# A change to a kernel

A Trainium2 kernel in raw Bass. Each change is traced through the code before it is run; then its result is given, and at the end why.

## The inputs

From the reference program:

~~~python
D_MODEL = 2048
BATCH = 1
SEQ = 512
DEPTH = 1
D_M = D_MODEL
N_M_HEADS = 8
M_V_DIM = D_M // N_M_HEADS
M_QK_DIM = M_V_DIM // 2
D_QK = N_M_HEADS * M_QK_DIM
D_G = D_MODEL
N_G_HEADS = 8
G_DIM = D_G // N_G_HEADS
D_MIX = D_M + D_G
CHUNK = 128
CONV_W = 4
EPS = 1e-6
COL_SIZES = (D_QK, D_QK, D_M, D_M, D_M, N_M_HEADS, N_M_HEADS, D_G, D_G, D_G)
D_IN = sum(COL_SIZES)
_first_inputs = first_inputs
_narrow_inputs = first_inputs
DEPTH_2 = 2
N_META = 16
D_MIX_2 = D_MODEL
CONV_W_2 = D_MIX_2 // 4
CONV_K = 31
HEAD_DIM = 64
N_HEADS = (D_MIX_2 // 2) // HEAD_DIM
N_KV = 4
GROUP = N_HEADS // N_KV
ATT_W = N_HEADS * HEAD_DIM
KV_W = N_KV * HEAD_DIM
WINDOW = 128
BLOCK = 128
ROT_DIM = HEAD_DIM // 4
ROPE_THETA = 500000.0
LRU_W = D_MIX_2 // 4
LRU_HEADS = 8
LRU_HEAD_DIM = LRU_W // LRU_HEADS
LRU_CONV_K = 4
LRU_C = 8.0
IN_WIDTHS = (CONV_W_2, CONV_W_2, CONV_W_2,
             ATT_W, KV_W, KV_W, ATT_W,
             LRU_W, LRU_W)
IN_TOTAL = sum(IN_WIDTHS)
LN_EPS = 1e-5
def setup_inputs(seed=0):
    out = dict(first_inputs(seed))
    for name, value in second_inputs(seed + 1).items():
        if name != "x":
            out[name + "_2"] = value
    return out
def setup_inputs(seed=0):
    import zlib
    import numpy as np
    out = dict(_drawn_inputs(seed))
    spreads = {}
    factors = {'ln_in_g_2': 2.855,
     'conv_dw_b_2': 8.0,
     'conv_ln_g_2': 52.567,
     'conv_ln_b_2': 53.044,
     'conv_pw_b_2': 38.531,
     'attn_sinks_2': 47.819,
     'lru_conv_b_2': 7.919,
     'lru_ba_2': 196.26,
     'lru_bx_2': 64.0,
     'ln_in_b_2': 3.76}
    for name, (base, spread) in spreads.items():
        noise = np.random.default_rng([zlib.crc32(name.encode()), seed]).standard_normal(out[name].shape)
        drawn = base * np.exp(spread * noise) if base else spread * noise
        out[name] = __import__('jax').numpy.asarray(drawn.astype(out[name].dtype))
    for name, factor in factors.items():
        out[name] = (out[name] * factor).astype(out[name].dtype)
    return out
~~~

## The kernel

This version passes the check below. Parts that the changes do not touch are left out, as marked.

~~~python
from contextlib import ExitStack
import numpy as np
import concourse.bass as bass
from concourse import mybir
F32 = mybir.dt.float32
F32R = mybir.dt.float32r
ACT = mybir.ActivationFunctionType
ALU = mybir.AluOpType
AX = mybir.AxisListType
ds = bass.ds
P = 128
D = 2048
KT = D // P
# ... lines 14 to 26 left out
L = NM + S
LH = L // 2
LAYERS = 2
CW = D // 4
CT = CW // P
# ... lines 32 to 34 left out
GROUP = 4
NH = NKV * GROUP
BLK = 128
LN_EPS = 1e-5
ALPHA = (2.0 * LAYERS) ** 0.25
RTAPS = 4
# ... lines 41 to 52 left out
U_LAYER = U_OUT_G + 8
N_LAYER = 29
O_K, O_V, O_GRP, O_CG, O_PW, O_OUT = 0, 1, 2, 18, 20, 21
Y_ATT, Y_LRU, Y_CONV = 0, 8, 12
K_IDENT, K_ONES, K_TRI, K_ROT = 0, P, 2 * P, 3 * P
K_MASK0 = 4 * P
K_MASK = K_MASK0 + NM + BLK
K_CAUS = K_MASK + NM + 2 * BLK
K_COS = K_CAUS + NM
K_SIN = K_COS + L
K_ALL = K_SIN + L
PR_NORM, PR_CONVW, PR_CONVB, PR_MNORM, PR_FINAL = 0, 16, 80, 96, 112
# ... lines 65 to 72 stand in the diff
def program(nc, a, out):
    consts = a["shape_constants"]
    x_t = nc.dram_tensor("x_feature_major", (P, KT, S), F32, kind="Internal").ap()
    x_res = nc.dram_tensor("residual_stream", (P, KT, L), F32, kind="Internal").ap()
    gate_rows = nc.dram_tensor("gate_rows", (H, 2, S), F32, kind="Internal").ap()
    w_in = a["w_in"].rearrange("(k p) n -> p k n", p=P)
    w_out = a["w_out"].rearrange("(k p) n -> p k n", p=P)
    w_in2 = a["w_in_2"].rearrange("l (k p) n -> p (l k) n", p=P)
    w_out2 = a["w_out_2"].rearrange("l (k p) n -> p (l k) n", p=P)
    w_pw = a["conv_pw_w_2"].rearrange("l (k p) n -> p (l k) n", p=P)
    x_nat = a["x"].rearrange("o (i p) d -> p (o i) d", p=P)
    out_nat = out.rearrange("o (i p) d -> p (o i) d", p=P)
    with ExitStack() as ctx:
        base = (nc.sbuf_base + 31) // 32 * 32
        limit = nc.sbuf_top
        class Region:
            def __init__(self, at):
                self.at = at
            def take(self, name, shape, dt=F32):
# ... lines 92 to 94 left out
                t = nc.alloc_sbuf_tensor_at(name, shape, dt, offset=self.at)
                self.at += (size + 31) // 32 * 32
                assert self.at <= limit, (name, self.at - limit)
                return t
        r0 = Region(base)
        ps = ctx.enter_context(nc.psum_tensor("ps", [P, 8, 512], F32))
        xh = r0.take("x_high", [P, KT, L], F32R)
        xl = r0.take("x_low", [P, KT, L], F32R)
        wh = r0.take("w_high", [P, 4, 4, 256], F32R)
        wl = r0.take("w_low", [P, 4, 4, 256], F32R)
        raw = r0.take("w_raw", [P, 4, 4, 256])
        ident = r0.take("ident", [P, P])
        ones = r0.take("ones", [P, P])
        tri_at = r0.at
        tri = r0.take("tri", [P, P])
        par = r0.take("par", [P, 2, P])
        pl = nc.alloc_sbuf_tensor_at("par_layer", [P, 2, P], F32, offset=r0.at - 2 * P * 4)
        small = r0.take("small", [P, 64])
        at = r0.take("a_t", [P, ST, H])
        big = r0.at
        r1 = Region(big)
        yg = r1.take("y_g", [P, KT, S])
        ym_at = r1.at
        ym = r1.take("y_m", [P, KT, S])
        acc = nc.alloc_sbuf_tensor_at("acc", [P, KT, S], F32, offset=ym_at)
        work = r1.at
        xs = nc.alloc_sbuf_tensor_at("x_scaled", [P, ST, D], F32, offset=big)
        xn = nc.alloc_sbuf_tensor_at("x_natural", [P, ST, D], F32, offset=ym_at)
        rp = Region(work)
        stage = rp.take("x_stage", [P, 4, S])
        prow = rp.take("par_rows", [P, 2, P])
        ra = Region(ym_at)
# ... lines 127 to 137 left out
        assert ra.at <= work
# ... lines 139 to 152 left out
        pj_at = rc.at
        pj = rc.take("p_tiles", [P, 5 * 256])
        sq = nc.alloc_sbuf_tensor_at("square", [P, 2, S], F32, offset=pj_at)
        rd = nc.alloc_sbuf_tensor_at("recip_bc", [P, S], F32, offset=rc.at)
# ... lines 157 to 162 left out
        res = r2.take("residual", [P, KT, L])
        y2_at = r2.at
        y2 = r2.take("y_layer", [P, KT, L])
        work2 = r2.at
        rr = Region(big)
        krw = nc.alloc_sbuf_tensor_at("k_raw", [P, 2, L], F32, offset=big)
# ... lines 169 to 174 left out
        shape_at = rr.at
# ... lines 176 to 183 left out
        assert rr.at <= y2_at, rr.at - y2_at
        chi = nc.alloc_sbuf_tensor_at("c_high", [P, CT, L], F32R, offset=big)
        clo = nc.alloc_sbuf_tensor_at("c_low", [P, CT, L], F32R, offset=big + CT * L * 4)
        cgt = nc.alloc_sbuf_tensor_at("c_gate_silu", [P, CT, L], F32, offset=big + 2 * CT * L * 4)
        prow2 = nc.alloc_sbuf_tensor_at("par_rows_layer", [P, 2, P], F32, offset=work2)
# ... lines 189 to 195 left out
        rx = rw.take("rx_raw", [P, RTAPS + L])
        cacc = rw.take("c_partial", [P, L])
        wa = nc.alloc_sbuf_tensor_at("w_a_diag", [P, P], F32, offset=tri_at)
        wx = rw.take("w_x_diag", [P, P])
        half = (4 * (NM + 2 * BLK) + NM) * 4
        assert 2 * L * 4 <= half
        rcv = nc.alloc_sbuf_tensor_at("r_conv", [P, L], F32, offset=work2)
        rga = nc.alloc_sbuf_tensor_at("r_gate_a", [P, L], F32, offset=work2 + L * 4)
        rgx = nc.alloc_sbuf_tensor_at("r_gate_x", [P, L], F32, offset=work2 + half)
        rth = nc.alloc_sbuf_tensor_at("r_tanh", [P, L], F32, offset=work2 + half + L * 4)
        rgs = t1
        rn = Region(ro.at)
        mnat = nc.alloc_sbuf_tensor_at("meta_natural", [NM, D], F32, offset=rn.at)
        lrb = rn.take("norm_scale_bc", [P, L])
# ... lines 210 to 215 left out
        ssum = rn.take("rms_square_sum", [P, L])
        csq = nc.alloc_sbuf_tensor_at("c_square", [P, CT, L], F32, offset=big + 3 * CT * L * 4)
        outn = nc.alloc_sbuf_tensor_at("out_natural", [P, 4, ST, D // 4], F32, offset=big)
# ... lines 219 to 226 left out
        xh_done = sem("xh_done")
# ... lines 228 to 244 left out
        acc_in, tmp_used, meta_in, meta_tr, meta_ok = (
            sem("acc_in"), sem("tmp_used"), sem("meta_in"), sem("meta_tr"), sem("meta_ok"))
        ln_local, ln_mean, mu_ok, ln_m2, ln_mm, ln_rt, ln_sub, ln_t, y_full = (
            sem("ln_local"), sem("ln_mean"), sem("mu_ok"), sem("ln_m2"), sem("ln_mm"), sem("ln_rt"), sem("ln_sub"),
            sem("ln_t"), sem("y_full"))
# ... lines 250 to 257 left out
        c_taken, rw_in, r_conved, r_mm, r_act, r_act2, r_w, r_sqrt, lru_done, pads_ok = (
            sem("c_taken"), sem("rw_in"), sem("r_conved"), sem("r_mm"), sem("r_act"), sem("r_act2"), sem("r_w"), sem("r_sqrt"),
            sem("lru_done"), sem("pads_ok"))
# ... lines 261 to 271 left out
        plr = lambda c, n: pl[:, c // P, c % P:c % P + n]
        plc = lambda c: pl[:, c // P, c % P:c % P + 1]
# ... lines 274 to 276 left out
        def _(sp):
# ... lines 278 to 303 left out
            with sp.Fori(0, LAYERS) as l:
# ... lines 305 to 320 left out
                load(U + O_PW, lambda j, r: w_pw[:, ds(CT * l + r.start, 2), j * P:(j + 1) * P], wide=P)
                with sp.Fori(0, 8) as d:
                    load(U + O_OUT + d, lambda j, r: w_out2[:, ds(KT * l + (4 * j + CT) % KT + r.start, r.stop - r.start),
# ... lines 324 to 330 left out
        def _(pool):
# ... lines 332 to 353 left out
            pool.wait_ge(gr_stored, 16)
            pool.wait_ge(yg_done, H)
            with pool.Fori(0, H) as h:
                pool.wait_ge(h_ready, h)
                pool.dma_start(bc[:], gate_rows[ds(h, 1)].squeeze(0).partition_broadcast(P)).then_inc(bc_in, 16)
            pool.wait_ge(x_ready, 2 * KT)
            for i in range(4):
                pool.wait_ge(x_stored[i], 16 * KT // 4)
            pool.dma_start(acc[:], x_t).then_inc(acc_in, 16)
            pool.dma_start(mnat[:], a["meta_tokens_2"]).then_inc(meta_in, 16)
            def norm(n):
# ... lines 365 to 373 stand in the diff
                        w = a[name].rearrange("l h i j -> i (l h) j")
                        for o in range(2):
                            pool.dma_start(m[o * HD:(o + 1) * HD, o * HD:(o + 1) * HD].unsqueeze(1),
                                           w[:, ds(8 * l + 2 * g + o, 1), :]).then_inc(rw_in, 16)
                    G = NKV * l + g
                    A = NH * l + GROUP * g
                    W3 = NM + 2 * BLK
                    ct = y2[:, ds(Y_CONV + g, 1), :].squeeze(1)
                    def normed(i):
                        pool.drain()
                        pool.wait_ge(att_sum, A + i + 1)
# ... lines 385 to 391 left out
                    def taps(a0, a1):
                        for j in range(a0, a1):
                            wj = pl[:, 0, ds(CT * j + g, 1)].broadcast_to([P, L])
# ... lines 395 to 400 left out
                                ins = pool.tensor_tensor(ct, ct, t1[:], ALU.add)
                        return ins
                    pool.drain()
                    pool.wait_ge(res_out, 16 * l + 16)
                    pool.wait_ge(evac, 2 * (U_LAYER + N_LAYER * l + O_GRP + 4 * g + 1) + 2)
                    pool.tensor_tensor(cra[:, TAPS - 1:], cra[:, TAPS - 1:], agt[:, 0, :], ALU.mult).then_inc(c_gated, 1)
                    normed(0)
                    taps(0, 3)
                    normed(1)
                    taps(3, 6)
                    normed(2)
# ... lines 412 to 418 stand in the diff
                wc = slice(m * P, (m + 1) * P)
                pe.matmul(dst, wh[:, j, kt, wc], xh[:, k, tok], start=first, stop=False)
                pe.matmul(dst, wh[:, j, kt, wc], xl[:, k, tok], start=False, stop=False)
                return pe.matmul(dst, wl[:, j, kt, wc], xh[:, k, tok], start=False, stop=last)
            def three_t(dst, k, tok, j, kt, first, last):
                pe.matmul(dst, xh[:, k, tok], wh[:, j, kt, :], start=first, stop=False)
                pe.matmul(dst, xl[:, k, tok], wh[:, j, kt, :], start=False, stop=False)
                return pe.matmul(dst, xh[:, k, tok], wl[:, j, kt, :], start=False, stop=last)
            def begin(U, m):
                if not (isinstance(U, int) and U == 0):
                    pe.wait_ge(evac, 2 * U + m - 1)
# ... lines 430 to 550 left out
                last = pe.transpose(ps[:, 5, d * NM:(d + 1) * NM], mnat[:, d * P:(d + 1) * P], ident[0:NM, 0:NM])
            last.then_inc(meta_tr, 1)
            with pe.Fori(0, 8) as d:
                unit(U_OUT_G + d, 2 * KT)
            def sum_features(src, n, bank):
                for d in range(n):
                    for q in range(2):
                        last = pe.matmul(ps[:, bank + q, 0:LH], ones[:], src(d)[:, q * LH:(q + 1) * LH],
                                         start=(d == 0), stop=(d == n - 1))
                return last
            def norm(n):
                pe.wait_ge(ln_local, n + 1)
# ... lines 563 to 571 stand in the diff
                pe.wait_ge(pl_in, 16 * 12 * (l + 1))
                pe.transpose(ps[:, 4, 0:P], prow2[:, 0, :], ident[:])
                pe.transpose(ps[:, 5, 0:ROWS_L2], prow2[0:ROWS_L2, 1, :], ident[0:ROWS_L2, 0:ROWS_L2]).then_inc(pl_tr, 1)
                unit_tokens(U + O_V, fill, 0, [
                    [(ps[:, i // 2, i % 2 * 256:(i % 2 + 1) * 256], NM + i * P) for i in range(ST)],
                    [(ps[:, 2, 0:256], 0)]])
                with pe.Fori(0, NKV) as g:
                    V = U + O_GRP + 4 * g
                    G = NKV * l + g
                    A = NH * l + GROUP * g
                    def rotate(t):
                        if t == 0:
# ... lines 584 to 655 left out
                    def recur(t):
# ... lines 657 to 662 left out
                        for q in range(2):
                            last = pe.matmul(ps[:, 4 + q, 0:LH], (wa, wx)[t][:], rcv[:, q * LH:(q + 1) * LH],
                                             start=True, stop=True)
                        last.then_inc(r_mm, 1)
                    def behind(first):
                        def hook(n):
                            n += first
# ... lines 670 to 685 left out
                def c_mean():
# ... lines 687 to 689 left out
                    sum_features(lambda d: y2[:, Y_CONV + d, :], CT, 4).then_inc(cn_mean, 1)
                def c_var():
                    pe.wait_ge(cn_sq, CT * (l + 1))
                    sum_features(lambda d: csq[:, d, :], CT, 6).then_inc(cn_mm, 1)
                unit(U + O_CG, fill, wide=True, hook=lambda n: c_mean() if n == 6 else None)
                unit(U + O_CG + 1, fill, wide=True, hook=lambda n: c_var() if n == 0 else None)
                pe.wait_ge(c_ready, CT * (l + 1))
                pe.wait_ge(cn_rt, l + 1)
                pe.wait_ge(evac, 2 * (U + O_PW))
                for t in range(CT):
                    pe.wait_ge(lo_ready, 4 * (U + O_PW) + t + 1)
                    for k in range(CT):
                        for q in range(2):
                            tok = slice(q * LH, (q + 1) * LH)
                            dst = ps[:, 2 * t + q, 0:LH]
                            first = pe.matmul(dst, wh[:, t, k, 0:P], chi[:, k, tok], start=(k == 0), stop=False)
                            if t == k == q == 0:
                                first.then_inc(pass0_done, 1)
                            pe.matmul(dst, wh[:, t, k, 0:P], clo[:, k, tok], start=False, stop=False)
                            last = pe.matmul(dst, wl[:, t, k, 0:P], chi[:, k, tok], start=False, stop=(k == CT - 1))
# ... lines 710 to 716 stand in the diff
                    pe.wait_ge(y_full, LAYERS * KT + d + 1)
                    if k == 0 and q >= 2:
                        pe.wait_ge(fin_act, 2 * q - 2)
                        pe.wait_ge(fin_dve, 2 * q - 2)
                    for i in range(ST):
                        last = pe.transpose(ps[:, 4 * (q % 2) + i, k * P:(k + 1) * P], y2[:, d, NM + i * P:NM + (i + 1) * P], ident[:])
                last.then_inc(fin_tr, 1)
        @block.scalar
        def _(act):
            def high(U, j):
                act.wait_ge(raw_full[j], 32 * U + 32)
                if not (isinstance(U, int) and U == 0):
                    act.wait_ge(piece_used, 4 * U - 3 + j)
                act.activation(wh[:, j], raw[:, j], ACT.Copy).then_inc(hi_ready, 1)
# ... lines 731 to 735 left out
            def take(U, m, dst, src, fn=ACT.Copy, **kw):
# ... lines 737 to 742 left out
            act.sem_inc(x_ss, 1)
            for j in range(4):
                high(0, j)
            act.wait_ge(par_tr, 1)
            act.activation(par[:, 0, :], ps[:, 0, 0:P], ACT.Copy)
            act.activation(par[:, 1, 0:ROWS1], ps[:, 1, 0:ROWS1], ACT.Copy).then_inc(par_ok, 1)
            act.wait_ge(x_var, 1)
            act.activation(small[:, 8:12], small[:, 4:8], ACT.Sqrt).then_inc(x_sd, 1)
            for d in range(KT):
# ... lines 752 to 754 left out
                act.activation(stage[:, d % 4, :], ps[:, 4 + d % 4, :], ACT.Copy).then_inc(tr_raw_free, 1)
            act.drain()
            for d in range(KT):
                act.wait_ge(tr_sc, d + 1)
                act.activation(xh[:, d, 0:S], ps[:, 4 + d % 4, :], ACT.Copy, scale=par[:, 0, PR_NORM + d:PR_NORM + d + 1])\
                   .then_inc(xh_done, 1)
            take(0, 0, li[:], ps[0:H, 0, :], ACT.Identity, bias=small[0:H, 60:61])
            for j in range(4):
                high(1, j)
            take(0, 1, xf[:], ps[0:H, 1, :], ACT.Identity, bias=small[0:H, 61:62])
# ... lines 765 to 769 left out
            act.activation(wst[:].rearrange("p h t -> p (h t)"), ps[:, 4:6, :].rearrange("p a n -> p (a n)"), ACT.Copy)\
               .then_inc(wst_ok, 1)
            act.wait_ge(rs_mm, 1)
            act.activation(rsb[:].rearrange("p h t -> p (h t)"), ps[:, 6:8, :].rearrange("p a n -> p (a n)"), ACT.Copy)\
# ... lines 774 to 776 left out
            with act.Fori(0, H) as h:
                U = U_SGU + 3 * h
                act.wait_ge(vn_ready, h)
                for m in range(2):
                    take(U, m, vg[:, 2 * m:2 * m + 2, :], ps[:, m, :].rearrange("p (a n) -> p a n", a=2), ACT.Gelu_apprx_tanh)
                    if m == 0:
                        for j in range(4):
                            high(U + 1, j)
                act.wait_ge(a_var, h + 1)
                act.activation(small[:, 52:56], small[:, 48:52], ACT.Sqrt).then_inc(a_sd, 1)
                act.wait_ge(ug_used, h)
                for m in range(2):
                    take(U + 1, m, ug[:, m, :], ps[:, m, :], ACT.Gelu_apprx_tanh)
                    if m == 0:
                        for j in range(4):
                            high(U + 2, j)
                act.wait_ge(yg_done, h)
                for m in range(2):
                    take(U + 2, m, zg[:, m, :], ps[:, m, :], ACT.Silu)
                    if m == 0:
                        for j in range(4):
                            high(U + 3, j)
            act.wait_ge(at_tr, 1)
            act.activation(at[:].rearrange("p i h -> p (i h)"), ps[:, 6, 0:ST * H], ACT.Copy).then_inc(at_ok, 1)
            act.wait_ge(yg_done, H)
            act.drain()
            with act.Fori(0, H) as h:
                U = U_MLSTM + 4 * h
                def silu(t, n, col):
                    act.wait_ge(cq_done, 2 * h + n)
                    act.activation(t[:], t[:], ACT.Silu, bias=par[:, 0, ds(col + h, 1)]).then_inc(qk_ready, 1)
# ... lines 808 to 810 left out
                for j in range(4):
                    high(U + 1, j)
# ... lines 813 to 820 left out
                for j in range(4):
                    high(U + 2, j)
                take(U + 1, 1, vv[:, 2:4, :], ps[:, 1, :].rearrange("p (a n) -> p a n", a=2))
                take(U + 2, 0, og[:, 0, :], ps[:, 0, :], ACT.Sigmoid)
                high(U + 3, 0)
                act.wait_ge(pv_m, h + 1)
                act.activation(rd[:], ps[:, 6, :], ACT.Abs).then_inc(den_abs, 1)
                for j in range(1, 4):
                    high(U + 3, j)
                act.wait_ge(h_ready, h + 1)
                act.activation(sq[:], ym[:, ds(2 * h, 2), :], ACT.Square).then_inc(sq_ready, 1)
                take(U + 2, 1, og[:, 1, :], ps[:, 1, :], ACT.Sigmoid)
# ... lines 833 to 835 left out
                act.activation(rd[:], ps[:, 7, :], ACT.Sqrt, scale=1.0 / DV, bias=small[:, 62:63]).then_inc(rms_rt, 1)
                for j in range(4):
                    high(U + 4, j)
                act.wait_ge(zz_used, 2 * h + 1)
                take(U + 3, 1, zz[:], ps[:, 1, :], ACT.Silu)
            def fill_piece(j, src, wide):
                for k in (4 * j, 4 * j + 2):
                    act.activation(xh[:, k:k + 2, 0:wide], src[:, k:k + 2, 0:wide], ACT.Copy).then_inc(xh_done, 2)
# ... lines 844 to 847 left out
            for half_, U0 in ((0, U_OUT_M), (1, U_OUT_G)):
                with act.Fori(0, 7) as d:
                    for m in range(2):
                        act.wait_ge(tmp_used, 16 * half_ + 2 * d + m + 1)
                        take(U0 + d, m, tmp[:, m, :], ps[:, m, :])
                        if m == 0:
                            for j in range(4):
                                high(U0 + d + 1, j)
                act.wait_ge(tmp_used, 16 * half_ + 15)
                take(U0 + 7, 0, tmp[:, 0, :], ps[:, 0, :])
                if half_ == 0:
                    for j in range(4):
                        high(U_OUT_G, j)
                        fill_piece(j, yg, S)
                act.wait_ge(tmp_used, 16 * half_ + 16)
                take(U0 + 7, 1, tmp[:, 1, :], ps[:, 1, :])
                if half_ == 0:
                    act.wait_ge(meta_tr, 1)
                    act.wait_ge(x_ready, 3 * KT)
# ... lines 867 to 895 stand in the diff
                    act.dma_start(prow2[row % P:row % P + n, row // P, :], v[ds(l, 1)].squeeze(0)).then_inc(pl_in, 16)
                    row += n
                act.dma_start(small[:, 0:NH], a["attn_sinks_2"][ds(l, 1)].squeeze(0).partition_broadcast(P)).then_inc(sink_in, 16)
                for m in range(2):
                    take(U + O_K, m, two(krw[:, m, :]), halves(2 * m))
                    if m == 0:
                        for j in range(4):
                            high(U + O_V, j)
                act.wait_ge(pl_tr, l + 1)
                act.activation(pl[:, 0, :], ps[:, 4, 0:P], ACT.Copy)
                act.activation(pl[:, 1, 0:ROWS_L2], ps[:, 5, 0:ROWS_L2], ACT.Copy).then_inc(pl_ok, 1)
                act.drain()
                act.activation(small[:, 41:45], plr(PL_LAM, CT), ACT.Abs)
# ... lines 909 to 911 left out
                for j in range(4):
                    high(U + O_V + 1, j)
# ... lines 914 to 916 left out
                act.wait_ge(pads_ok, 1)
                with act.Fori(0, NKV) as g:
# ... lines 919 to 921 left out
                    def exps(i):
                        act.wait_ge(att_max, A + i + 1)
                        w = NM + 2 * BLK
                        for n in range(ST):
                            p = pb[:, i % 2, n * w:n * w + (w if n else NM + BLK)]
                            act.activation(p, p, ACT.Exp, bias=small[:, 21 + n:22 + n], accum_out=small[:, 26 + n:27 + n])
                        p = pb[0:NM, i % 2, 4 * w:4 * w + NM]
                        act.activation(p, p, ACT.Exp, bias=small[0:NM, 25:26], accum_out=small[0:NM, 30:31])
                        act.activation(small[:, 31:36], small[:, 21:26], ACT.Exp,
                                       bias=small[:, ds(GROUP * g + i, 1)]).then_inc(att_exp, 1)
                    def turned(i, n):
                        act.wait_ge(pt_done, 4 * A + 4 * i + n + 1)
                        if n == 0:
                            act.activation(ptm[:], ps[0:NM, 6, 3 * BLK:3 * BLK + NM], ACT.Copy)
                        if n == 1 and i % 2:
                            act.wait_ge(o_taken, 2 * G + i // 2)
                            act.activation(mo[:], ps[:, 6, 3 * BLK + 2 * NM:3 * BLK + 3 * NM], ACT.Copy)
                        act.activation(pts[:, n % 2, :], ps[:, 6, 0:3 * BLK], ACT.Copy).then_inc(pt_evac, 1)
                    def gate(t, dst, b):
                        act.wait_ge(r_mm, 2 * G + t + 1)
                        act.activation(two(dst[:]), halves(4), ACT.Sigmoid, bias=pl[:, 1, ds(b - P + g, 1)]).then_inc(r_act, 1)
                    act.wait_ge(rope_done, 3 * G)
                    take(V, 0, two(qrw[:, 0, :]), halves(0))
                    high(V + 1, 0)
                    high(V + 1, 1)
                    high(V + 1, 2)
                    take(V, 1, two(qrw[:, 1, :]), halves(2))
                    high(V + 1, 3)
                    act.wait_ge(pv_done, A)
                    act.activation(vgr[:], v2[:, :, ds(HD * g, HD)], ACT.Copy).then_inc(vgr_ready, 1)
# ... lines 952 to 954 left out
                    high(V + 2, 0)
                    high(V + 2, 1)
                    high(V + 2, 2)
                    exps(0)
                    act.wait_ge(o_taken, 2 * G)
                    take(V + 1, 1, two(agt[:, 0, :]), halves(2), ACT.Sigmoid)
                    high(V + 2, 3)
# ... lines 962 to 968 left out
                    high(V + 3, 0)
                    turned(1, 0)
                    high(V + 3, 1)
                    turned(1, 1)
                    high(V + 3, 2)
                    exps(2)
                    turned(1, 2)
                    take(V + 2, 1, two(agt[:, 1, :]), halves(2), ACT.Silu)
                    high(V + 3, 3)
                    turned(1, 3)
                    turned(2, 0)
                    turned(2, 1)
                    exps(3)
                    turned(2, 2)
                    take(V + 3, 0, two(rx[:, RTAPS - 1:RTAPS - 1 + L]), halves(0))
                    turned(2, 3)
                    high(V + 4, 0)
                    turned(3, 0)
# ... lines 987 to 992 stand in the diff
                    high(V + 4, 3)
                    gate(1, rgx, PL_BX)
                    act.wait_ge(c_part, G + 1)
                    take(V + 3, 1, two(rgs[:]), halves(2), ACT.Silu)
                    act.drain()
                    act.activation(rth[:], rga[:], ACT.Tanh, scale=small[:, ds(49 + g, 1)])
                    act.drain()
                    act.activation(rga[:], rga[:], ACT.Exp, scale=small[:, ds(45 + g, 1)]).then_inc(r_act2, 1)
                    act.wait_ge(r_w, G + 1)
                    act.activation(rth[:], rth[:], ACT.Sqrt).then_inc(r_sqrt, 1)
                act.wait_ge(lru_done, NKV * (l + 1))
                C = U + O_CG
                take(C, 0, two(cgt[:, 0, :]), halves(0), ACT.Silu)
                for j in range(3):
                    high(C + 1, j)
                for d in range(CT):
                    act.wait_ge(cn_c, CT * l + d + 1)
                    act.activation(csq[:, d, :], y2[:, Y_CONV + d, :], ACT.Square).then_inc(cn_sq, 1)
                high(C + 1, 3)
                take(C, 1, two(cgt[:, 1, :]), halves(2), ACT.Silu)
                act.wait_ge(cn_mm, l + 1)
                act.activation(two(lrb[:]), halves(6), ACT.Sqrt, scale=1.0 / CW, bias=small[:, 63:64]).then_inc(cn_rt, 1)
                for d in range(CT):
                    act.wait_ge(cn_t, CT * l + d + 1)
                    act.activation(y2[:, Y_CONV + d, :], y2[:, Y_CONV + d, :], ACT.Silu, bias=pl[:, 1, PL_CLB - P + d:PL_CLB - P + d + 1])
                    act.drain()
                    act.activation(chi[:, d, :], y2[:, Y_CONV + d, :], ACT.Copy).then_inc(cn_hi, 1)
                take(C + 1, 0, two(cgt[:, 2, :]), halves(0), ACT.Silu)
                for j in range(4):
                    high(C + 2, j)
                    if j < 3:
                        fill_piece(j, y2, L)
                take(C + 1, 1, two(cgt[:, 3, :]), halves(2), ACT.Silu)
                act.wait_ge(c_ready, CT * (l + 1))
                W = U + O_PW
                for t in range(CT):
                    act.wait_ge(piece_used, 4 * W + t + 1)
                    ins = act.activation(two(y2[:, Y_CONV + t, :]), halves(2 * t), ACT.Identity,
                                         bias=pl[:, 1, PL_PWB - P + t:PL_PWB - P + t + 1])
# ... lines 1032 to 1034 left out
                    act.sem_inc(pw_done, 1)
                    high(W + 1, t)
                for t in range(CT):
                    act.wait_ge(y_conv, CT * l + t + 1)
                    act.activation(xh[:, Y_CONV + t, :], y2[:, Y_CONV + t, :], ACT.Copy).then_inc(xh_done, 1)
                act.wait_ge(res_out, 16 * (l + 1))
                for c in range(4):
                    act.dma_start(res[:, 4 * c:4 * c + 4, :], x_res[:, 4 * c:4 * c + 4, :]).then_inc(res_in[c], 16)
                def out_unit(d, more):
                    for m in range(2):
                        act.wait_ge(tmp_used, 32 + KT * l + 2 * d + m + 1)
                        take(U + O_OUT + d, m, two(tmp2[:, m, :]), halves(2 * m))
                        if m == 0 and more:
                            for j in range(4):
                                high(U + O_OUT + d + 1, j)
# ... lines 1050 to 1056 stand in the diff
                    act.activation(outn[:, q, i, :], ps[:, 4 * (q % 2) + i, :], ACT.Copy).then_inc(fin_act, 1)
        @block.vector
        def _(dve):
            def low(U, j):
                dve.wait_ge(hi_ready, 4 * U + j + 1)
                dve.tensor_tensor(wl[:, j], raw[:, j], f(wh[:, j]), ALU.subtract).then_inc(lo_ready, 1)
            def lows(U, js=range(4)):
                for j in js:
                    low(U, j)
            def log1p(w, q, p, z):
                dve.tensor_scalar(w, z, 2.0, None, ALU.add)
                dve.drain()
# ... lines 1069 to 1082 left out
            dve.memset(small[:, 63:64], LN_EPS)
# ... lines 1084 to 1091 left out
            lows(0)
            dve.wait_ge(par_ok, 1)
            for d in range(KT):
                dve.wait_ge(xh_done, d + 1)
                dve.scalar_tensor_tensor(xl[:, d, 0:S], ps[:, 4 + d % 4, :], par[:, 0, PR_NORM + d:PR_NORM + d + 1],
                                         f(xh[:, d, 0:S]), ALU.mult, ALU.subtract).then_inc(x_ready, 1)
            lows(1)
# ... lines 1099 to 1115 left out
            with dve.Fori(0, H) as h:
                U = U_SGU + 3 * h
                lows(U + 1)
# ... lines 1119 to 1134 left out
                for c in range(2):
                    dve.scalar_tensor_tensor(svr[:, c, :], rsb[:, ds(h, 1), :].squeeze(1), par[:, 1, ds(PR_SGUB - P + 2 * h + c, 1)],
# ... lines 1137 to 1139 left out
                for c in range(2):
                    last = dve.scalar_tensor_tensor(sv[:, c, :].rearrange("p (n t) -> p n t", t=P),
                                                    ps[:, 4 + c, :].rearrange("p (n t) -> p n t", t=P),
                                                    par[:, 1, ds(PR_SGUW - P + 2 * h + c, 1)],
                                                    svr[:, c:c + 1, :].broadcast_to([P, ST, P]), ALU.mult, ALU.add)
                last.then_inc(sv_done, 1)
                lows(U + 2)
# ... lines 1147 to 1149 left out
                lows(U + 3)
# ... lines 1151 to 1155 left out
            with dve.Fori(0, H) as h:
                U = U_MLSTM + 4 * h
                def conv(dst, col):
                    dve.tensor_scalar(dst[:], cr[:, 0:S], par[:, 0, ds(PR_CONVW + col + h, 1)], None, ALU.mult)
                    dve.drain()
                    for j in range(1, 4):
                        ins = dve.scalar_tensor_tensor(dst[:], cr[:, j:j + S], par[:, 0, ds(PR_CONVW + 16 * j + col + h, 1)],
# ... lines 1163 to 1169 left out
                lows(U + 1)
# ... lines 1171 to 1175 left out
                for j in range(ST):
                    dve.tensor_scalar(pj[:, shift[j]:shift[j] + S - j * P], bc[:, 0, j * P:S], at[:, j, ds(h, 1)], 0.0,
# ... lines 1178 to 1185 left out
                lows(U + 2)
                low(U + 3, 0)
# ... lines 1188 to 1194 left out
                lows(U + 3, range(1, 4))
# ... lines 1196 to 1201 left out
                lows(U + 4)
# ... lines 1203 to 1207 left out
                for c in range(2):
                    y = ym[:, ds(2 * h + c, 1), :].squeeze(1)
                    last = dve.scalar_tensor_tensor(y, y, par[:, 0, ds(PR_MNORM + 2 * h + c, 1)], og[:, c, :], ALU.mult, ALU.mult)
                last.then_inc(ym_done, 1)
            def fill_piece(j, src, wide, base):
                for k in (4 * j, 4 * j + 2):
                    dve.wait_ge(xh_done, base + k + 2)
                    dve.tensor_tensor(xl[:, k:k + 2, 0:wide], src[:, k:k + 2, 0:wide], f(xh[:, k:k + 2, 0:wide]), ALU.subtract)\
                       .then_inc(x_ready, 2)
            def spread(k):
                dve.drain()
                dve.tensor_tensor(dif[:], k, res[:, 0, :], ALU.subtract)
# ... lines 1220 to 1225 left out
            dve.memset(small[:, 59:60], LN_EPS * EPS)
            dve.memset(dsum[:], 0.0)
            dve.memset(dsqs[:], 0.0)
            dve.memset(ssum[:, NM:L], 0.0)
            dve.memset(ssum[:, 0:NM], (1.0 - EPS) * D / P)
# ... lines 1231 to 1233 left out
            for half_, U0 in ((0, U_OUT_M), (1, U_OUT_G)):
                def add(d, m):
# ... lines 1236 to 1239 left out
                    if half_:
                        dve.drain()
                        r = res[:, ds(k, 1), :].squeeze(1)
                        dve.tensor_scalar(r[:, NM:L], dst, par[:, 0, ds(PR_FINAL + k, 1)], None, ALU.mult)
                        dve.tensor_tensor(dsq[:, NM:L], dst, dst, ALU.mult)
                        dve.drain()
                        dve.tensor_tensor(ssum[:, NM:L], ssum[:, NM:L], dsq[:, NM:L], ALU.add)
# ... lines 1247 to 1249 left out
                else:
                    dve.wait_ge(meta_ok, 1)
                lows(U0 + 1)
                for m in range(2):
                    add(0, m)
                with dve.Fori(1, 7) as d:
                    lows(U0 + d + 1)
                    for m in range(2):
                        add(d, m)
                if half_ == 0:
                    for j in range(4):
                        low(U_OUT_G, j)
# ... lines 1262 to 1274 stand in the diff
                dve.wait_ge(mu_ok, n + 1)
                dve.tensor_tensor(dif[:], dif[:], mub[:], ALU.subtract)
                dve.drain()
# ... lines 1278 to 1307 stand in the diff
                dve.wait_ge(lam_exp, l + 1)
                z, w, q, p = small[:, 41:45], small[:, 45:49], small[:, 49:53], small[:, 53:57]
                log1p(w, q, p, z)
                dve.tensor_scalar(z, plr(PL_LAM, CT), -1.0, 0.0, ALU.mult, ALU.max)
                dve.drain()
                dve.scalar_tensor_tensor(z, p, 2.0, z, ALU.mult, ALU.add)
                dve.drain()
                dve.tensor_scalar(w, z, -8.0, None, ALU.mult)
                dve.tensor_scalar(q, z, 8.0, None, ALU.mult).then_inc(sp_ok, 1)
                dve.wait_ge(shape_in, 16 * (l + 1))
                dve.wait_ge(sink_in, 16 * (l + 1))
                dve.wait_ge(res_out, 16 * (l + 1))
                lows(U + O_V + 1)
                with dve.Fori(0, NKV) as g:
# ... lines 1322 to 1347 left out
                    def taps(a0, a1):
# ... lines 1349 to 1351 left out
                        for j in range(a0, a1):
                            wj = pl[:, 0, ds(CT * j + g, 1)]
                            if j == PTAPS:
                                dve.tensor_scalar(cacc[:], cra[:, j:j + L], wj, pl[:, 0, ds(PL_DWB + g, 1)], ALU.mult, ALU.add)
# ... lines 1356 to 1358 left out
                    def attended(c):
                        dve.wait_ge(pv_done, A + 2 * c + 2)
                        dve.wait_ge(evac, 2 * (V + 2) + c + 1)
                        y = y2[:, ds(Y_ATT + 2 * g + c, 1), :].squeeze(1)
# ... lines 1363 to 1374 left out
                    lows(V + 1)
# ... lines 1376 to 1380 left out
                    low(V + 2, 0)
                    scored(0, 2)
                    low(V + 2, 1)
                    scored(0, 3)
                    low(V + 2, 2)
                    scored(1, 0)
                    summed(0)
                    low(V + 2, 3)
# ... lines 1389 to 1397 left out
                    low(V + 3, 0)
                    scored(2, 2)
                    low(V + 3, 1)
                    taps(13, 14)
                    scored(2, 3)
                    low(V + 3, 2)
                    scored(3, 0)
                    summed(2)
                    low(V + 3, 3)
# ... lines 1407 to 1417 left out
                    rwc = lambda j: pl[:, 1, ds(PL_RW - P + CT * j + g, 1)]
                    dve.tensor_scalar(rcv[:], rx[:, 0:L], rwc(0), pl[:, 1, ds(PL_RB - P + g, 1)], ALU.mult, ALU.add)
                    for j in range(1, RTAPS):
# ... lines 1421 to 1423 left out
                    low(V + 4, 0)
                    taps(17, 18)
                    low(V + 4, 1)
                    taps(18, 19)
                    low(V + 4, 2)
                    taps(19, 20)
                    low(V + 4, 3)
# ... lines 1431 to 1446 left out
                    dve.tensor_tensor(y2[:, ds(Y_LRU + g, 1), :].squeeze(1), rth[:], rgs[:], ALU.mult).then_inc(lru_done, 1)
                    taps(24, TAPS)
                    dve.wait_ge(c_part, G + 1)
                    ct = y2[:, ds(Y_CONV + g, 1), :].squeeze(1)
                    dve.tensor_tensor(ct, ct, cacc[:], ALU.add).then_inc(c_taken, 1)
                C = U + O_CG
                yc = lambda d: y2[:, Y_CONV + d, :]
                dve.drain()
                lows(C + 1, range(3))
                dve.wait_ge(cn_mean, l + 1)
                for d in range(CT):
                    dve.scalar_tensor_tensor(two(yc(d)), halves(4), -1.0 / CW, two(yc(d)), ALU.mult, ALU.add).then_inc(cn_c, 1)
                low(C + 1, 3)
                dve.wait_ge(cn_rt, l + 1)
                dve.reciprocal(lrb[:], lrb[:])
                dve.drain()
                for d in range(CT):
                    dve.scalar_tensor_tensor(yc(d), yc(d), plc(PL_CLG + d), lrb[:], ALU.mult, ALU.mult).then_inc(cn_t, 1)
                for d in range(CT):
                    dve.wait_ge(cn_hi, CT * l + d + 1)
                    dve.tensor_tensor(clo[:, d, :], yc(d), f(chi[:, d, :]), ALU.subtract).then_inc(c_ready, 1)
                for j in range(4):
                    low(C + 2, j)
                    if j < 3:
                        fill_piece(j, y2, L, norm_fill(l) + KT)
# ... lines 1472 to 1477 stand in the diff
                        dve.wait_ge(evac, 2 * (C + 1) + 2)
                    dve.tensor_tensor(yc(t), yc(t), cgt[:, t, :], ALU.mult).then_inc(y_conv, 1)
                    low(W + 1, t)
                for t in range(CT):
                    dve.wait_ge(xh_done, norm_fill(l) + KT + Y_CONV + t + 1)
                    dve.tensor_tensor(xl[:, Y_CONV + t, :], yc(t), f(xh[:, Y_CONV + t, :]), ALU.subtract).then_inc(x_ready, 1)
                def add(d, m):
                    dve.wait_ge(evac, 2 * (U + O_OUT + d) + m + 1)
                    dst = res[:, ds(2 * d + m, 1), :].squeeze(1)
                    dve.scalar_tensor_tensor(dst, dst, ALPHA, tmp2[:, m, :], ALU.mult, ALU.add).then_inc(tmp_used, 1)
                    spread(dst)
                for c in range(4):
                    dve.wait_ge(res_in[c], 16 * (l + 1))
                lows(W + 2)
                for m in range(2):
                    add(0, m)
                with dve.Fori(1, 7) as d:
                    lows(U + O_OUT + d + 1)
                    for m in range(2):
# ... lines 1497 to 1503 stand in the diff
                    dve.tensor_copy(outn[:, q, i, :], ps[:, 4 * (q % 2) + i, :]).then_inc(fin_dve, 1)
def shape_constants():
    c = np.zeros((P, K_ALL), np.float32)
    i = np.arange(P)
    c[:, K_IDENT:K_IDENT + P] = np.eye(P)
    c[:, K_ONES:K_ONES + P] = 1.0
    c[:, K_TRI:K_TRI + P] = i[:, None] <= i[None, :]
    half = HD // 4 // 2
    for o in (0, HD):
        for d in range(half):
            c[o + half + d, K_ROT + o + d] = -1.0
# ... lines 1515 to 1530 left out
NAMES = ["x", "norm_w", "w_in", "conv_w", "conv_b", "b_igate", "b_fgate", "mlstm_norm_w", "sgu_norm_w", "sgu_norm_b",
         "w_spatial", "b_spatial", "w_out", "final_norm_w", "meta_tokens_2", "ln_in_g_2", "ln_in_b_2", "w_in_2",
         "conv_dw_w_2", "conv_dw_b_2", "conv_ln_g_2", "conv_ln_b_2", "conv_pw_w_2", "conv_pw_b_2", "attn_sinks_2",
         "lru_conv_w_2", "lru_conv_b_2", "lru_wa_2", "lru_ba_2", "lru_wx_2", "lru_bx_2", "lru_lambda_2", "w_out_2",
         "ln_post_g_2", "ln_post_b_2"]
# ... lines 1536 to 1547 left out
~~~

## The check

Each version is built for the chip and then run in the instruction-level simulator with its race detector on. The run must end, and the outputs must be finite and agree with the reference within bounds. A version can fail by a data race, a semaphore race, a deadlock, NaN or inf, wrong values, a read of memory that it has not written, or a refusal by the build. The simulator fills memory that was never written with NaN and refuses most reads of bytes that still belong to an earlier tile. The race detector takes semaphore waits and drains, with what follows from them, as order. Queue order serves between TensorE's matmuls and transposes, except in the row-tile case below; on another engine it does not order a compute instruction's write after an earlier compute instruction's read, whatever the distance. It also counts as data races, when nothing orders them, two engines on one PSUM bank and 32-partition quadrant, reads included; two matmuls from different row tiles of one tiling mode into one bank and quadrant; and two Pool instructions in which different Q7 cores both read or both write the same 16 partitions, the cores being counted from each operand's start partition. A wait on an engine's compute instruction covers its earlier compute instructions. Most reads of SBUF or PSUM bytes last written under another tensor's name are refused, padding included.

## Change 1, to the kernel above

~~~diff
--- before.py
+++ after.py
@@ -65,8 +65,9 @@
 PR_SGUW, PR_SGUB, PR_LNG, PR_LNB = 128, 144, 160, 176
 PL_DW, PL_DWB = 0, TAPS * CT
 PL_CLG, PL_CLB, PL_PWB = 128, 132, 136
-PL_RW, PL_RB, PL_BA, PL_BX, PL_LAM = 140, 156, 160, 164, 168
-PL_PG, PL_PB = 172, 188
+PL_RW, PL_RB = 140, 156
+PL_PG, PL_PB = PR_LNG, PR_LNB
+PL_BA, PL_BX, PL_LAM = 192, 196, 200
 PL_END = 204
 ROWS1, ROWS_L2 = 64, PL_END - P
 LOG1P = [1.0 / (2 * n + 1) for n in range(9)]
@@ -365,9 +366,9 @@
                 pool.wait_ge(mu_ok, n + 1)
                 for d in range(KT):
                     pool.tensor_tensor(res[:, d, :], res[:, d, :], mub[:], ALU.subtract).then_inc(ln_sub, 1)
-            norm(0)
-            pool.wait_ge(pads_ok, 1)
             with pool.Fori(0, LAYERS) as l:
+                norm(l)
+                pool.wait_ge(pads_ok, 1)
                 with pool.Fori(0, NKV) as g:
                     pool.wait_ge(r_mm, 2 * NKV * l + 2 * g)
                     for m, name in ((wa, "lru_wa_2"), (wx, "lru_wx_2")):
@@ -412,7 +413,7 @@
                     taps(6, PTAPS).then_inc(c_part, 1)
                     normed(3)
                 pool.drain()
-                norm(l + 1)
+            norm(LAYERS)
         @block.tensor
         def _(pe):
             def three(dst, k, w, tok, m, j, kt, first, last):
@@ -563,9 +564,8 @@
                 sum_features(lambda d: dif[:], 1, 4).then_inc(ln_mean, 1)
                 pe.wait_ge(ln_m2, n + 1)
                 sum_features(lambda d: dsqs[:], 1, 6).then_inc(ln_mm, 1)
-            pe.wait_ge(meta_ok, 1)
-            norm(0)
             with pe.Fori(0, LAYERS) as l:
+                norm(l)
                 U = U_LAYER + N_LAYER * l
                 fill = (4 + 2 * l) * KT - KT
                 unit(U + O_K, fill, wide=True)
@@ -710,7 +710,7 @@
                     last.then_inc(piece_used, 1)
                 with pe.Fori(0, 8) as d:
                     unit(U + O_OUT + d, fill + KT, wide=True)
-                norm(l + 1)
+            norm(LAYERS)
             for q in range(4):
                 for k in range(4):
                     d = 4 * q + k
@@ -867,29 +867,34 @@
                     act.drain()
                     act.activation(res[:, :, 0:NM], ps[:, 5, 0:KT * NM].rearrange("p (d n) -> p d n", n=NM), ACT.Copy)\
                        .then_inc(meta_ok, 1)
-            def norm(n, b, eps):
-                act.activation(small[:, 58:59], eps, ACT.Sqrt)
+            def norm(n, U=None):
+                eps = small[:, 59:60]
+                act.activation(small[:, 58:59], small[:, 63:64], ACT.Sqrt)
                 act.wait_ge(ln_mean, n + 1)
                 act.activation(two(mub[:]), halves(4), ACT.Copy, scale=1.0 / P).then_inc(mu_ok, 1)
+                if U is not None:
+                    high(U, 0)
                 act.wait_ge(ln_mm, n + 1)
                 act.activation(two(lrb[:]), halves(6), ACT.Sqrt, scale=1.0 / D, bias=eps).then_inc(ln_rt, 1)
+                if U is not None:
+                    for j in range(1, 4):
+                        high(U, j)
                 for d in range(KT):
                     act.wait_ge(ln_t, KT * n + d + 1)
-                    act.activation(y2[:, d, :], res[:, d, :], ACT.Identity, bias=b(d)).then_inc(y_full, 1)
-                    act.drain()
-                    act.activation(xh[:, d, :], y2[:, d, :], ACT.Copy).then_inc(xh_done, 1)
-            norm(0, lambda d: par[:, 1, PR_LNB - P + d:PR_LNB - P + d + 1], small[:, 59:60])
+                    act.activation(y2[:, d, :], res[:, d, :], ACT.Identity, bias=plc(PL_PB + d)).then_inc(y_full, 1)
+                    if U is not None:
+                        act.drain()
+                        act.activation(xh[:, d, :], y2[:, d, :], ACT.Copy).then_inc(xh_done, 1)
             with act.Fori(0, LAYERS) as l:
                 U = U_LAYER + N_LAYER * l
-                for j in range(4):
-                    high(U, j)
+                norm(l, U)
                 act.wait_ge(x_ready, 4 * KT + 2 * KT * l)
                 act.dma_start(x_res, y2[:]).then_inc(res_out, 16)
                 act.dma_start(kshape[:], consts[:, K_ROT:K_ALL]).then_inc(shape_in, 16)
                 row = 0
                 for name, n in (("conv_dw_w_2", TAPS * CT), ("conv_dw_b_2", CT), ("conv_ln_g_2", CT), ("conv_ln_b_2", CT),
-                                ("conv_pw_b_2", CT), ("lru_conv_w_2", RTAPS * CT), ("lru_conv_b_2", CT), ("lru_ba_2", CT),
-                                ("lru_bx_2", CT), ("lru_lambda_2", CT), ("ln_post_g_2", KT), ("ln_post_b_2", KT)):
+                                ("conv_pw_b_2", CT), ("lru_conv_w_2", RTAPS * CT), ("lru_conv_b_2", CT), ("ln_post_g_2", KT),
+                                ("ln_post_b_2", KT), ("lru_ba_2", CT), ("lru_bx_2", CT), ("lru_lambda_2", CT)):
                     v = a[name]
                     v = (v.rearrange("l j (t p) -> l (j t) p", p=P) if len(v.shape) == 3
                          else v.rearrange("l (t p) -> l t p", p=P))
@@ -987,6 +992,7 @@
                     high(V + 4, 1)
                     turned(3, 1)
                     high(V + 4, 2)
+                    act.activation(small[:, 58:59], small[:, 63:64], ACT.Sigmoid)
                     turned(3, 2)
                     gate(0, rga, PL_BA)
                     turned(3, 3)
@@ -1050,7 +1056,7 @@
                 with act.Fori(0, 7) as d:
                     out_unit(d, True)
                 out_unit(7, False)
-                norm(l + 1, lambda d: plc(PL_PB + d), small[:, 63:64])
+            norm(LAYERS)
             for q in range(4):
                 act.wait_ge(fin_tr, q + 1)
                 for i in range(2):
@@ -1262,13 +1268,13 @@
                         fill_piece(j, yg, S, 2 * KT)
                 for m in range(2):
                     add(7, m)
-            def norm(n, g, first=False):
+            def norm(n, U=None):
                 dve.drain()
                 dve.scalar_tensor_tensor(dif[:], dsum[:], 1.0 / KT, res[:, 0, :], ALU.mult, ALU.add).then_inc(ln_local, 1)
                 dve.tensor_tensor(dsq[:], dsum[:], dsum[:], ALU.mult)
                 dve.drain()
                 dve.scalar_tensor_tensor(dsqs[:], dsq[:], -1.0 / KT, dsqs[:], ALU.mult, ALU.add)
-                if first:
+                if U is not None:
                     dve.drain()
                     dve.scalar_tensor_tensor(dsqs[:], ssum[:], LN_EPS, dsqs[:], ALU.mult, ALU.add)
                 dve.drain()
@@ -1278,30 +1284,36 @@
                 dve.scalar_tensor_tensor(dsq[:], dif[:], float(KT), dif[:], ALU.mult, ALU.mult)
                 dve.drain()
                 dve.tensor_tensor(dsqs[:], dsqs[:], dsq[:], ALU.add).then_inc(ln_m2, 1)
+                if U is not None:
+                    low(U, 0)
                 dve.drain()
                 dve.wait_ge(ln_rt, n + 1)
                 dve.reciprocal(lrb[:], lrb[:])
                 dve.drain()
-                for d in range(KT + 2):
+                for d in range(KT + 2 if U is not None else KT):
                     if d < KT:
                         dve.wait_ge(ln_sub, KT * n + d + 1)
-                        dve.scalar_tensor_tensor(res[:, d, :], res[:, d, :], g(d), lrb[:], ALU.mult, ALU.mult).then_inc(ln_t, 1)
-                    if d >= 2:
+                        dve.scalar_tensor_tensor(res[:, d, :], res[:, d, :], plc(PL_PG + d), lrb[:], ALU.mult, ALU.mult).then_inc(ln_t, 1)
+                    if U is not None and d in (4, 6, 8):
+                        low(U, d // 2 - 1)
+                    if U is not None and d >= 2:
                         e = d - 2
                         dve.wait_ge(xh_done, norm_fill(n) + e + 1)
                         dve.tensor_tensor(xl[:, e, :], y2[:, e, :], f(xh[:, e, :]), ALU.subtract).then_inc(x_ready, 1)
             norm_fill = lambda n: (3 + 2 * n) * KT
-            norm(0, lambda d: par[:, 1, PR_LNG - P + d:PR_LNG - P + d + 1], first=True)
             dve.drain()
-            dve.memset(wa[:], 0.0)
-            dve.memset(wx[:], 0.0)
             dve.memset(small[:, 16:41], 1.0)
             dve.drain()
-            dve.sem_inc(pads_ok, 1)
             dve.sem_inc(s_taken, 2)
             with dve.Fori(0, LAYERS) as l:
                 U = U_LAYER + N_LAYER * l
-                lows(U)
+                norm(l, U)
+                dve.drain()
+                dve.memset(small[:, 59:60], LN_EPS)
+                dve.memset(wa[:], 0.0)
+                dve.memset(wx[:], 0.0)
+                dve.drain()
+                dve.sem_inc(pads_ok, 1)
                 lows(U + O_V)
                 dve.memset(cra[:, 0:TAPS - 1], 0.0)
                 dve.memset(rx[:, 0:RTAPS - 1], 0.0).then_inc(zeros_ok, 1)
@@ -1472,6 +1484,7 @@
                 W = U + O_PW
                 dve.memset(dsum[:], 0.0)
                 dve.memset(dsqs[:], 0.0)
+                dve.memset(ssum[:], 0.0)
                 for t in range(CT):
                     dve.wait_ge(pw_done, CT * l + t + 1)
                     if t == CT - 1:
@@ -1497,7 +1510,7 @@
                         add(d, m)
                 for m in range(2):
                     add(7, m)
-                norm(l + 1, lambda d: plc(PL_PG + d))
+            norm(LAYERS)
             for q in range(4):
                 dve.wait_ge(fin_tr, q + 1)
                 for i in range(2, 4):
~~~

### Trace

1. Hunks in order.
- Constants: PL_PG and PL_PB become PR_LNG and PR_LNB. PL_BA, PL_BX and PL_LAM move to 192, 196 and 200.
- Pool: norm(l) and `wait_ge(pads_ok, 1)` enter the layer loop; norm(LAYERS) follows it.
- PE: norm(l) enters the loop; the `meta_ok` wait goes.
- ACT: norm takes U, reads eps from small[59], writes a warm-up to small[58], interleaves high(U, j), and takes its bias from pl. The parameter row order changes. A Sigmoid into small[58] is added.
- DVE: norm takes U, takes its gain from pl, and interleaves low(U, j). The memsets of wa and wx and the `pads_ok` increment enter the layer loop, small[59] is rewritten there, and ssum is zeroed per layer.

2. Do the new constants match the new row order? With TAPS = 31 and CT = 4, the rows run: taps 0–123, dw_b 124, ln_g 128, ln_b 132, pw_b 136, lru_conv_w 140–155, lru_conv_b 156–159, post_g 160–175, post_b 176–191, ba 192, bx 196, lambda 200–203. PR_LNG = 160 and PR_LNB = 176, so PL_PG and PL_PB agree, and PL_END is 204. There are still 12 DMAs, so `pl_in, 16 * 12 * (l + 1)` holds. No row group straddles row 128.

3. Does hoisting high/low into norm deadlock? At l = 0, DVE increments ln_local, PE gives ln_mean, ACT gives mu_ok and then runs high(U, 0). DVE passes `wait_ge(mu_ok, n + 1)`, increments ln_m2, then low(U, 0) waits for hi_ready 4U+1, which needs only that high. ACT then waits ln_mm, fed by ln_m2, and gives ln_rt before highs 1–3. DVE at d = 4, 6, 8 runs lows 1, 2, 3, while ACT has issued those highs before its ln_t loop. high needs piece_used 4U-3+j, which is the preceding unit's pieces; PE finishes that unit before its own norm. The chain has no cycle in the printed lines. The load side is left out.

4. Are the counts of norm(LAYERS) sound? It gives KT y_full, so the final transposes reach 2·KT + d + 1. It gives no xh_done or x_ready, and the printed waits on those inside the loop end earlier: norm_fill(l) for l = 0 and 1, and x_ready at 4·KT + 2·KT·l.

5. Does eps change under a reader? At n = 0, small[59] holds LN_EPS·EPS. DVE rewrites it after norm(0), having waited ln_rt, which ACT increments on the Sqrt that reads it. At n = 1 ACT reads it after ln_mm, which follows DVE's ln_m2, later than the memset and its drain. The ordering closes here. ssum is zeroed before norm(1), so its term adds nothing. Aliases of ssum are left out.

6. PE's lost `meta_ok` wait: PE's norm starts at `ln_local, n + 1`, and DVE increments ln_local after its own `dve.wait_ge(meta_ok, 1)`. Order follows through DVE.

7. Who wrote the bytes norm(0) now reads? `pl = nc.alloc_sbuf_tensor_at("par_layer", [P, 2, P], F32, offset=r0.at - 2 * P * 4)` sits just after `par = r0.take("par", [P, 2, P])`. par occupies 1024 bytes, so pl starts at par's first byte under another name. At n = 0 the DVE line `plc(PL_PG + d)` with d = 0 reads pl[:, 1, 32], and ACT's bias reads pl[:, 1, 48]. Their writer is `act.activation(par[:, 1, 0:ROWS1], ...)` with ROWS1 = 64, under the name "par".

8. Does any write under "par_layer" come first? The printed writes are `act.activation(pl[:, 0, :], ...)` and `pl[:, 1, 0:ROWS_L2]`, after `act.wait_ge(pl_tr, l + 1)`. That wait follows norm(l, U) in ACT's loop body, and PE's pl_tr transposes follow its own norm(l). So at l = 0 the read precedes the first write of pl. The old code used `par[:, 1, PR_LNG - P + d...]` for the first norm and plc only for later norms. The values would be right numerically, since rows 160–191 coincide, but the check refuses most reads of bytes last written under another tensor's name. The first such read is DVE's gain at d = 0, layer 0.

9. Do later norms have the same problem? By norm(1) ACT has written pl[:, 1, 0:76], so columns 32–63 are owned by pl. Only the first trip is affected.

10. Is `pads_ok` still a guard on the second trip? DVE memsets wa and wx, drains and increments pads_ok each layer: 1, then 2. Pool waits for the literal 1 on both trips. At l = 1, g = 0 Pool finishes its subtractions, finds pads_ok already 1 and `r_mm` ≥ 2·4·1 = 8 already met, then issues the DMAs into the diagonal blocks of wa and wx. DVE meanwhile still scales res, waits xh_done, writes xl, and only then executes `dve.memset(wa[:], 0.0)`. No printed wait orders that memset against the DMA. The memset could erase loaded weights. This is a second fault, a data race in layer 1.

11. The dummy Sigmoid reads small[63], set at start-up, and writes small[58], which no printed compute line consumes. It is legal on ACT, with SBUF operands.

12. Ranking: step 7's read occurs in layer 0, on every schedule, at the first gain multiply. Step 10's race needs layer 1. The refusal should therefore be met first, with the wa/wx race as the alternative outcome if the aliased read were let through. Forecast: refusal of a read of bytes still belonging to "par".

Verdict before the run: it reads memory that it has not written, or goes out of bounds (chance of passing: 4 in 100).

### Result

The version read memory that it had not written, or went out of bounds.

~~~text
RuntimeError: Attempt to read data for sbuf tensor par_layer_58 (id: 15) accessed memory that's potentially conflicting with
  - par_57 (line 96, 
~~~

## Trying a fix

Steps 7 and 8 found it: the message's par_layer_58 is `pl`, read in norm(0), and par_57 is `par`, from line 96's `take`. Columns 32 to 63 need a write under `pl` first. Step 10's race on `wa` needs per-layer `pads_ok` counts.

~~~diff
--- before.py
+++ after.py
@@ -369,5 +369,5 @@
             with pool.Fori(0, LAYERS) as l:
                 norm(l)
-                pool.wait_ge(pads_ok, 1)
+                pool.wait_ge(pads_ok, l + 1)
                 with pool.Fori(0, NKV) as g:
                     pool.wait_ge(r_mm, 2 * NKV * l + 2 * g)
@@ -886,4 +886,7 @@
                         act.drain()
                         act.activation(xh[:, d, :], y2[:, d, :], ACT.Copy).then_inc(xh_done, 1)
+            act.wait_ge(ln_local, 1)
+            act.activation(pl[:, 1, PL_PG - P:PL_PB - P + KT], par[:, 1, PR_LNG - P:PR_LNB - P + KT], ACT.Copy)
+            act.drain()
             with act.Fori(0, LAYERS) as l:
                 U = U_LAYER + N_LAYER * l
@@ -920,5 +923,5 @@
                 act.drain()
                 act.wait_ge(krd_in, 128 * (l + 1))
-                act.wait_ge(pads_ok, 1)
+                act.wait_ge(pads_ok, l + 1)
                 with act.Fori(0, NKV) as g:
                     V = U + O_GRP + 4 * g
~~~

The copy keeps the values and gives columns 32 to 63 to `pl` before DVE passes `mu_ok`. DVE raises `ln_local` without needing a later ACT step, so the new wait closes no cycle. `pads_ok` reaches 1 and 2, matching the waits and ordering each memset before its weight DMAs. The main risk is the added `ssum` memset: its aliases are left out, and a conflict there could have stayed hidden. Chance of passing: 80 in 100.

The patched version passed the check.

The run confirms that the copy answers the refusal (not run on a chip). It rewrites the same values in the same bytes, so that hunk only quiets the check. The `ln_local` wait adds no needed order: `mu_ok` already covers the gain reads, and nothing printed reads columns 32 to 63 earlier. Pool's `l + 1` closes step 10's race by the code, though no run tested it alone. ACT's has no printed need.

## Why change 1 failed

The check's stated rule decides the case: most reads of bytes last written under another tensor's name are refused, and this was one. Before the change the first norm read those columns through `par`, and later norms read through `pl` only after ACT had written it. By the code a chip would read the right first-norm parameters, so only the checker objects to this fault.

The second matter has its own rule: where a wait is the only order behind something done on every trip, and its semaphore is not reset between trips, its count must rise with the trip. Before the change one memset of each tensor and one increment stood ahead of the loop, so a wait for 1 was enough. Left at 1, Pool's wait could harm a chip, but the failing run stopped before layer 1 (not run).

The trace in hindsight. The forecast of the trace was right. Steps 7 and 8 decided it. Recounted: rows 160 and 176 minus P give columns 32 and 48, below ROWS1 = 64; ROWS_L2 = 204 − 128 = 76. Step 10's race was not run; r_mm is 2·NKV = 8 after layer 0, so both Pool waits are indeed already met at l = 1, g = 0. In the patched version Pool waits there for the second increment, which follows both memsets and a drain. Step 3 left the load side open and step 5 the aliases of ssum, both on left-out lines; the passing run reported no fault from either.

To carry over. When a change folds a first special case into a loop and so swaps one aliased tensor name for another, check on the first trip which name last wrote those bytes. When a memset and its increment move into a loop, check that the consumer's wait grows with the trip, unless the semaphore is reset between trips or other waits already order each trip's memset before its use.
